# A change to a kernel

A Trainium2 kernel in raw Bass for eight cores. Each change is traced through the code before it is run; then its result is given, and at the end why.

## The inputs

From the reference program:

~~~python
D_MODEL = 1024
BATCH = 16
SEQ = 2048
DEPTH = 2
N_META = 16
BLOCK = 128
PAD_FRONT = BLOCK - N_META
ATT_HEADS = 8
ATT_KV_HEADS = 2
ATT_HEAD_DIM = 64
ATT_WIDTH = ATT_HEADS * ATT_HEAD_DIM
ATT_KV_WIDTH = ATT_KV_HEADS * ATT_HEAD_DIM
WINDOW = 128
N_BUCKETS = 32
MAX_EXACT = N_BUCKETS // 2
MAX_DISTANCE = 128
RET_HEADS = 4
RET_HEAD_DIM = 128
RET_WIDTH = RET_HEADS * RET_HEAD_DIM
ROT_BASE = 10000.0
CONV_WIDTH = 512
CONV_K = 3
N_BRANCH = 3
BRANCH_WIDTH = 512
SPLITS = (ATT_WIDTH, ATT_KV_WIDTH, ATT_KV_WIDTH, ATT_WIDTH,
          RET_WIDTH, RET_WIDTH, RET_WIDTH, RET_WIDTH,
          CONV_WIDTH, CONV_WIDTH, CONV_WIDTH, CONV_WIDTH,
          N_BRANCH * D_MODEL)
PROJ_WIDTH = 8448
RMS_EPS = 1e-6
GN_EPS = 1e-6
NEG_INF = -1e30
kernel_name = "hybrid_gated_swa_retention_shortconv"
def setup_inputs(seed: int = 0) -> dict:
    key = jax.random.key(seed)
    ks = jax.random.split(key, 10)
    f32 = jnp.float32
    x = jax.random.normal(ks[0], (BATCH, SEQ, D_MODEL), f32)
    meta_tokens = jax.random.normal(ks[1], (N_META, D_MODEL), f32)
    rel_bias = 0.1 * jax.random.normal(ks[2], (N_BUCKETS, ATT_HEADS), f32)
    norm_pre = 1.0 + 0.01 * jax.random.normal(ks[3], (DEPTH, D_MODEL), f32)
    w_in = jax.random.normal(ks[4], (DEPTH, D_MODEL, PROJ_WIDTH), f32) * (D_MODEL ** -0.5)
    conv_w = jax.random.normal(ks[5], (DEPTH, CONV_K, CONV_WIDTH), f32) * (CONV_K ** -0.5)
    attn_sinks = 0.5 * jax.random.normal(ks[6], (DEPTH, ATT_HEADS), f32)
    w_branch = jax.random.normal(ks[7], (DEPTH, N_BRANCH, BRANCH_WIDTH, D_MODEL), f32) * (BRANCH_WIDTH ** -0.5)
    w_out = jax.random.normal(ks[8], (DEPTH, D_MODEL, D_MODEL), f32) * (D_MODEL ** -0.5)
    norm_post = 1.0 + 0.01 * jax.random.normal(ks[9], (DEPTH, D_MODEL), f32)
    return {"x": x, "meta_tokens": meta_tokens, "rel_bias": rel_bias, "norm_pre": norm_pre,
            "w_in": w_in, "conv_w": conv_w, "attn_sinks": attn_sinks, "w_branch": w_branch,
            "w_out": w_out, "norm_post": norm_post}
~~~

## The kernel

This version passes the check below. Parts that the changes do not touch are left out, as marked.

~~~python
import math
from contextlib import ExitStack
import numpy as np
import concourse.bass as bass
import concourse.mybir as mybir
from concourse.bass_utils import run_bass_kernel_spmd
F32 = mybir.dt.float32
BF16 = mybir.dt.bfloat16
I32 = mybir.dt.int32
ALU = mybir.AluOpType
AF = mybir.ActivationFunctionType
AX = mybir.AxisListType
D = 1024
PW = 8448
NM = 16
NEG = -1.0e30
RMS_EPS = 1e-6
GN_EPS = 1e-6
N_CORES = 8
NB = 4
LG = [math.log1p(-(2.0 ** (-5.0 - h))) for h in range(4)]
G128 = [math.exp(128.0 * g) for g in LG]
GMETA = [math.exp((NM - 128.0) * g) for g in LG]
class Buf:
    __slots__ = ("name", "writers", "readers")
    def __init__(self, name=""):
        self.name = name
        self.writers = {}
        self.readers = {}
class DmaSem:
    def __init__(self, sem, group=False):
        self.sem = sem
        self.count = 0
        self.group = group
# ... lines 35 to 38 left out
    def __init__(self, t, b, sems=(), pool=None):
        self.t = t
        self.b = b
        self.sems = sems
        self.pool = pool
ENGS = ("pe", "act", "dve", "pool", "sp")
class Rec:
    def __init__(self):
        self.calls = []
    def matmul(self, *a, **k):
        self.calls.append(lambda e: e.matmul(*a, **k))
    def transpose(self, *a, **k):
        self.calls.append(lambda e: e.transpose(*a, **k))
    def activation(self, *a, **k):
        self.calls.append(lambda e: e.activation(*a, **k))
    def copy(self, *a, **k):
        self.calls.append(lambda e: e.copy(*a, **k))
    def tensor_copy(self, *a, **k):
        self.calls.append(lambda e: e.tensor_copy(*a, **k))
    def tensor_tensor(self, *a, **k):
        self.calls.append(lambda e: e.tensor_tensor(*a, **k))
    def tensor_scalar(self, *a, **k):
        self.calls.append(lambda e: e.tensor_scalar(*a, **k))
    def scalar_tensor_tensor(self, *a, **k):
        self.calls.append(lambda e: e.scalar_tensor_tensor(*a, **k))
    def tensor_single_scalar(self, *a, **k):
        self.calls.append(lambda e: e.tensor_single_scalar(*a, **k))
    def tensor_reduce(self, *a, **k):
        self.calls.append(lambda e: e.tensor_reduce(*a, **k))
    def bn_stats(self, *a, **k):
        self.calls.append(lambda e: e.bn_stats(*a, **k))
    def bn_aggr(self, *a, **k):
        self.calls.append(lambda e: e.bn_aggr(*a, **k))
    def memset(self, *a, **k):
        self.calls.append(lambda e: e.memset(*a, **k))
    def reciprocal(self, *a, **k):
        self.calls.append(lambda e: e.reciprocal(*a, **k))
    def dma_start(self, *a, **k):
        self.calls.append(lambda e: e.dma_start(*a, **k))
    def wait_ge(self, *a, **k):
        self.calls.append(lambda e: e.wait_ge(*a, **k))
    def play(self, e):
        for f in self.calls:
            ins = f(e)
        return ins
class Sched:
    def __init__(self):
        self.q = {e: [] for e in ENGS}
        self.seen = {e: {} for e in ENGS}
        self.ncomp = {e: 0 for e in ENGS}
    @staticmethod
    def deps(reads, writes):
        for b in reads:
            yield from b.writers.values()
        for b in writes:
            yield from b.writers.values()
            yield from b.readers.values()
    def add(self, eng, fn, reads=(), writes=(), dma=None, end=0.0):
        rec = Rec()
        fn(rec)
# ... lines 99 to 150 left out
            def body(e, ops=ops, eng=eng):
                for op in ops:
                    for d in op.waits:
                        if d.dma is not None:
                            e.wait_ge(d.dma.sem, d.dma.count if d.dma.group else d.order)
                        else:
                            e.wait_ge(sems[d.eng], d.sigval)
                    ins = op.fn(e)
                    if op.dma is not None:
                        ins.then_inc(op.dma.sem, 16)
                    elif op.signal:
                        ins.then_inc(sems[eng], 1)
# ... lines 163 to 165 left out
    def __init__(self, n=1):
        self.n = n
        self.wait = []
class Pool:
    def __init__(self, items, name):
        self.free = list(items)
        self.name = name
        self.wait = []
        for it in self.free:
            it.pool = self
class Alloc:
    __slots__ = ("pool",)
    def __init__(self, pool):
        self.pool = pool
class Req:
    __slots__ = ("alts", "reads", "writes", "pools", "dma", "slack", "nbytes")
    def __init__(self, alts, reads=(), writes=(), pools=(), dma=None, slack=None, nbytes=0):
        self.alts = alts
        self.reads = list(reads)
        self.writes = list(writes)
        self.pools = pools
        self.dma = dma
        self.slack = slack
        self.nbytes = nbytes
class Flow:
    __slots__ = ("gen", "prio", "head", "seq", "name")
    def __init__(self, gen, prio, seq, name):
        self.gen = gen
        self.prio = prio
        self.seq = seq
        self.name = name
        self.head = None
LAT = 0.12
PE_SLACK = 0.6
DMA_RATE = 240e3
DMA_LAT = 2.2
class Weaver:
    def __init__(self, S):
        self.S = S
        self.t = {e: 0.0 for e in ENGS}
        self.busy = {e: 0.0 for e in ENGS}
        self.bus = [0.0, 0.0]
        self.live = []
        self.n = 0
        self.gaps = {}
        self.open = {}
    def spawn(self, gen, prio, name=""):
        self.n += 1
        f = Flow(gen, prio, self.n, name)
        self.open[self.n] = name
        self.step(f, None)
    def hit(self, tok):
        tok.n -= 1
        if tok.n == 0:
            w, tok.wait = tok.wait, []
            for f in w:
                self.step(f, None)
    def put(self, *items):
        for it in items:
            p = it.pool
            if p.wait:
                f = p.wait.pop(0)
                self.step(f, it)
            else:
                p.free.append(it)
# ... lines 231 to 254 left out
    def avail(it):
        t = 0.0
        for d in it.b.writers.values():
            t = max(t, d.end)
        for d in it.b.readers.values():
            t = max(t, d.end)
        return t
    def pick(self, pool, k=0):
        return sorted(pool.free, key=self.avail)[k]
# ... lines 264 to 287 left out
    def run(self):
        while self.live:
# ... lines 290 to 323 left out
            w = r.writes + [it.b for it in got]
            self.S.add(eng, (lambda e, fn=fn, got=got: fn(e, *got)) if got else fn, r.reads, w, r.dma, end)
            self.step(f, got)
        if self.open:
            raise RuntimeError("flows left waiting: " + ", ".join(sorted(set(self.open.values()))))
def t_act(n, ptr=0):
    return 0.17 + n * 0.00082 + 0.08 * ptr
def t_dps(n):
    return (n + 150) / 960.0
def t_dsb(n):
    return (n + 110) / 960.0
def t_pool(n):
    return 0.1 + n * 0.0023
def t_mm(k, n):
    return k * max(0.098, n / 2230.0 + 0.003)
def t5_bucket_np(d):
    d = np.asarray(d)
    n = np.maximum(d, 0)
    nf = np.maximum(n, 1).astype(np.float32)
    large = 16 + (np.log(nf / np.float32(16)) / np.float32(math.log(128 / 16)) * np.float32(16)).astype(np.int32)
    large = np.minimum(large, 31)
    return np.where(n < 16, n, large)
def bucket_runs():
    bk = t5_bucket_np(np.arange(128))
    runs = []
    d = 16
    while d < 128:
        e = d
        while e + 1 < 128 and bk[e + 1] == bk[d]:
            e += 1
        runs.append((int(bk[d]), d, e))
        d = e + 1
    return runs
def host_consts(npos):
    half = 64
    lin = np.linspace(0.0, 1.0, half, dtype=np.float32)
    theta = (np.float32(1.0) / np.power(np.float32(10000.0), lin)).astype(np.float32)
    pos = np.arange(npos).astype(np.float32)
    ang = (pos[None, :] * theta[:, None]).astype(np.float32)
    cos = np.cos(ang).astype(np.float32)
    sin = np.sin(ang).astype(np.float32)
    rot = np.stack([np.concatenate([cos, cos], 0), np.concatenate([sin, -sin], 0)], axis=1)
    lg = np.array(LG)
    i = np.arange(128, dtype=np.float64)
    cf = np.zeros((128, 528), np.float32)
    jj = np.arange(128)[:, None]
    ii = np.arange(128)[None, :]
    for h in range(4):
        cf[:, h * 128:(h + 1) * 128] = (ii >= jj) / G128[h]
        cf[:, 512 + h] = np.exp(-i * lg[h]) * (128.0 ** -0.5)
        cf[:, 516 + h] = GN_EPS * np.exp(-2.0 * i * lg[h]) / (G128[h] ** 2)
    ident = np.eye(128, dtype=np.float32)
    return np.ascontiguousarray(rot, dtype=np.float32), cf, ident
W_TILES = [
    ("akv", [(512, 768)]), ("aq", [(0, 512)]), ("rk", [(1792, 2304)]), ("rq", [(1280, 1792)]),
    ("rv", [(2304, 2816)]), ("ag", [(768, 1280)]), ("rg", [(2816, 3328)]),
    ("cc", [(3840, 4352)]), ("cx", [(4352, 4864)]), ("cg", [(4864, 5376)]), ("cb", [(3328, 3840)]),
]
G_ORDER = (2, 0, 1)
for _d in range(8):
    W_TILES.append(("m%d" % _d, [(5376 + g * 1024 + _d * 128, 5376 + g * 1024 + (_d + 1) * 128) for g in G_ORDER]))
def tile_plan():
    plan = {}
    off = 0
    for nm, rs in W_TILES:
        n = sum(b - a for a, b in rs)
        plan[nm] = (8, n, off)
        off += 8 * 128 * n
    for q in range(4):
        plan["b%d" % q] = (12, 256, off)
        off += 12 * 128 * 256
    for h in range(2):
        plan["o%d" % h] = (8, 512, off)
        off += 8 * 128 * 512
    return plan, off
def pack_weights(w_in, w_branch, w_out):
# ... lines 400 to 402 left out
    for l in range(depth):
        for nm, rs in W_TILES:
            kc, n, off = plan[nm]
            t = np.concatenate([w_in[l][:, a:b] for a, b in rs], axis=1)
            out[l, off:off + 1024 * n] = t.reshape(8, 128, n).transpose(1, 0, 2).ravel()
        for q in range(4):
# ... lines 409 to 416 left out
def pack_conv(conv_w):
    w = np.asarray(conv_w, np.float32)
    return np.ascontiguousarray(w.reshape(w.shape[0], 3, 4, 128).transpose(3, 0, 1, 2).reshape(128, -1))
class Chunk:
    pass
def build_program(nseq=2, nblk=16, depth=2):
    nc = bass.Bass("TRN2", target_bir_lowering=False)
    S = Sched()
    W = Weaver(S)
    SL = nblk * 128
    nck = nblk // NB
    CW = NB * 128
    plan, total = tile_plan()
    def din(name, shape):
        return nc.dram_tensor(name, list(shape), F32, kind="ExternalInput").ap()
# ... lines 432 to 435 left out
    wp_h = nc.dram_tensor("w_packed", [depth, total], F32, kind="ExternalInput")
# ... lines 437 to 442 left out
    out_d = nc.dram_tensor("out", [nseq, SL, D], F32, kind="ExternalOutput").ap()
    wb_h = nc.dram_tensor("w_bf16", [depth, total], BF16)
    xs_d = nc.dram_tensor("xs", [max(depth - 1, 1), nseq, SL, D], F32).ap()
    xm_d = nc.dram_tensor("xm", [max(depth - 1, 1), NM, D], F32).ap()
    G_h = nc.dram_tensor("Gscr", [8, 128, 384], F32)
    es = ExitStack()
    with es:
        cnt = [0]
        def sb(shape, dt, name):
            cnt[0] += 1
            nm = "%s_%d" % (name, cnt[0])
            return TB(es.enter_context(nc.sbuf_tensor(nm, list(shape), dt)), Buf(nm))
        def sem(name):
            cnt[0] += 1
            return es.enter_context(nc.semaphore("%s_%d" % (name, cnt[0])))
        def dsem(name, group=False):
            return DmaSem(sem(name), group)
        def pool(n, shape, dt, name, nsem=0):
            items = [sb(shape, dt, name) for _ in range(n)]
            for it in items:
                it.sems = [dsem("d_" + name) for _ in range(nsem)]
            return Pool(items, name)
        sems = {e: sem("s_" + e) for e in ENGS}
        ps_items = []
        for k in range(8):
            ps_items.append(TB(es.enter_context(nc.psum_tensor("ps%d" % k, [128, 512], F32)), Buf("ps%d" % k)))
        PS = Pool(ps_items, "psum")
# ... lines 470 to 480 left out
        gsem = [dsem("d_g") for _ in range(2)]
        rot = sb([128, 2, CW], F32, "rot")
        rot_sem = dsem("d_rot")
        rotm = sb([128, 2, NM], F32, "rotm")
# ... lines 485 to 502 left out
        Y = sb([128, 512], F32, "Y")
# ... lines 504 to 511 left out
        f_p = pool(12, [128, 512], F32, "f")
# ... lines 513 to 607 left out
        def prev_of(c):
            if c.meta:
                return None
            return by_key[(c.l, c.s, c.k - 1)] if c.k > 0 else by_key[(c.l, None, -1)]
        def before(c):
            j = c.i - 1
            while j >= 0 and chunks[j].meta:
                j -= 1
            return chunks[j] if j >= 0 else None
        def dve(fn, n, reads, writes=(), pools=(), dur=None):
            return Req([("dve", fn, t_dps(n) if dur is None else dur)], reads, writes, pools)
        def act(fn, n, reads, writes=(), pools=(), ptr=0):
            return Req([("act", fn, t_act(n, ptr))], reads, writes, pools)
        def either(fa, fd, n, reads, writes=(), pools=(), nd=None):
            return Req([("act", fa, t_act(n)), ("dve", fd, t_dps(n if nd is None else nd))], reads, writes, pools)
        def copy_alts(out, in_, n, reads, writes, pools=()):
            return either(lambda e: e.copy(out=out, in_=in_), lambda e: e.tensor_copy(out=out, in_=in_), n, reads, writes, pools)
        def rsqrt(dst, src, tmp, rw):
# ... lines 626 to 645 left out
        def w_tok(grp, nm):
            return w_box.setdefault((grp, nm), [Tok(), None])
# ... lines 648 to 692 left out
        def w_take(gi, nm):
            box = w_tok(gi, nm)
            yield box[0]
            kc, n, off = plan[nm]
            slot = box[1]
            return slot, slot.t[:, 0:kc * n].rearrange("p (a b) -> p a b", a=kc)
        def load_x(c, b, it, s_):
            r = c.T
            if c.l == 0:
                src = meta_d if c.meta else x_d[c.s, (c.k * NB + b) * 128:(c.k * NB + b + 1) * 128, :]
                rd = []
            else:
                src = xm_d[c.l - 1] if c.meta else xs_d[c.l - 1, c.s, (c.k * NB + b) * 128:(c.k * NB + b + 1) * 128, :]
                pc = by_key[(c.l - 1, c.s, c.k)]
                rd = [pc.stored[b]]
            return Req([("sp", lambda e: e.dma_start(out=it.t[0:r, :], in_=src), 0.0)], rd, [it.b], dma=s_, nbytes=r * 4096)
        def norm_flow():
            lay = -1
            for c in chunks:
                if c.l != lay:
                    lay = c.l
                    yield Req([("sp", lambda e, l=lay: e.dma_start(out=gpre.t[:], in_=npre_d[l:l + 1, :].broadcast_to([128, D])), 0.0)],
                              [], [gpre.b], dma=gsem[0], nbytes=1 << 19)
                    yield dve(lambda e: e.tensor_scalar(out=gpre.t[:], in0=gpre.t[:], scalar1=32.0, scalar2=None, op0=ALU.mult),
                              1024, [gpre.b], [gpre.b])
                c.hT = yield Alloc(hTm_p if c.meta else hT_p)
                r = c.T
                for b0 in range(0, c.nb, 2):
# ... lines 721 to 732 left out
                    for j in range(nbb):
                        hh = yield Alloc(h_p)
                        hs.append(hh)
                        yield act(lambda e, j=j, hh=hh: e.activation(out=hh.t[0:r, :], in_=xs[j].t[0:r, :], func=AF.Square,
                                                                   accum_out=st.t[0:r, j:j + 1]),
                                  1250, [xs[j].b], [hh.b, st.b])
                    yield dve(lambda e: e.tensor_scalar(out=st.t[0:r, 2:2 + nbb], in0=st.t[0:r, 0:nbb], scalar1=1024.0 * RMS_EPS,
                                                        scalar2=None, op0=ALU.add), 2, [st.b], [st.b], dur=0.16)
                    yield from rsqrt(st.t[0:r, 4:4 + nbb], st.t[0:r, 2:2 + nbb], tmp, [st.b])
                    for j in range(nbb):
                        hh = hs[j]
                        yield dve(lambda e, j=j, hh=hh: e.scalar_tensor_tensor(
                            out=hh.t[0:r, :], in0=xs[j].t[0:r, :], scalar=st.t[0:r, 4 + j:5 + j], in1=gpre.t[0:r, :],
                            op0=ALU.mult, op1=ALU.mult), 1100, [xs[j].b, st.b, gpre.b], [hh.b])
                        W.put(xs[j])
                        W.spawn(norm_out(c, bs[j], hh), 2, "norm_out")
                    W.put(st, tmp)
        def norm_out(c, b, hh):
            r = c.T
            def fn(e, ps):
                v = ps.t.bitcast(BF16)
                for k in range(8):
                    ins = e.transpose(out=v[:, k * r:(k + 1) * r], in_=hh.t[0:r, k * 128:(k + 1) * 128],
                                      identity=ident.t[0:r, 0:r])
                return ins
            (ps,) = yield Req([("pe", fn, t_mm(8, 128))], [hh.b, ident.b], pools=(PS,))
            W.put(hh)
            src = ps.t.bitcast(BF16)[:, 0:8 * r].rearrange("p (a b) -> p a b", a=8)
            yield copy_alts(c.hT.t[:, :, b * 128:b * 128 + r], src, 8 * r, [ps.b], [c.hT.b])
            W.put(ps)
            W.hit(c.hT_ok)
        def proj(c, slot, wv, col):
            def fn(e, ps):
                for k in range(8):
                    ins = e.matmul(ps.t[:, 0:c.W], lhsT=wv[:, k, col:col + 128], rhs=c.hT.t[:, k, 0:c.W],
                                   start=(k == 0), stop=(k == 7))
                return ins
            return Req([("pe", fn, t_mm(8, c.W))], [slot.b, c.hT.b], pools=(PS,), slack=0.15)
        def proj_tok(c, slot, wv, b, c0, n, o0, ps):
            r = c.T
            def fn(e):
                for k in range(8):
                    ins = e.matmul(ps.t[0:r, o0:o0 + n], lhsT=c.hT.t[:, k, b * 128:b * 128 + r], rhs=wv[:, k, c0:c0 + n],
                                   start=(k == 0), stop=(k == 7))
                return ins
            return fn
        def ev_q(c, ct, ps):
            yield act(lambda e: e.activation(out=c.qT.t[:, ct, 0:c.W], in_=ps.t[:, 0:c.W], func=AF.Copy, scale=0.125),
                      c.W, [ps.b], [c.qT.b])
            W.put(ps)
            W.hit(c.q_ok)
        def ev_k(c, ps):
            yield c.carried
            dst = kTm if c.meta else kT
            o = 0 if c.meta else 128
            n = c.W
            yield copy_alts(dst.t[:, 0, o:o + n], ps.t[:, 0:n], n, [ps.b], [dst.b])
            W.hit(c.kv_ok)
            yield copy_alts(dst.t[64:128, 1, o:o + n], ps.t[0:64, 0:n], n, [ps.b], [dst.b])
            W.hit(c.kv_ok)
            yield copy_alts(dst.t[0:64, 1, o:o + n], ps.t[64:128, 0:n], n, [ps.b], [dst.b])
            W.hit(c.kv_ok)
            W.put(ps)
        def ev_v(c, ps):
            yield c.carried
            r = c.T
            dst = Vxm if c.meta else Vx
            o = 0 if c.meta else 1
            yield act(lambda e: e.copy(out=dst.t[0:r, o:o + c.nb, :, 0:64],
                                       in_=ps.t[0:r, 0:c.nb * 128].rearrange("p (a b c) -> p a b c", a=c.nb, b=2)),
                      c.nb * 128, [ps.b], [dst.b])
            W.put(ps)
            W.hit(c.kv_ok)
        def carry(c):
            pc = prev_of(c)
            bc = before(c)
            if bc is not None:
                yield bc.S_done
                yield bc.PV_done
            yield pc.kv_ok
            if pc.meta:
                yield Req([("pool", lambda e: e.tensor_copy(out=kT.t[:, :, 128 - NM:128], in_=kTm.t[:]), 0.2)], [kTm.b], [kT.b])
                yield Req([("pool", lambda e: e.tensor_copy(out=Vx.t[0:NM, 0, :, :], in_=Vxm.t[:, 0, :, :]), 0.3)], [Vxm.b], [Vx.b])
            else:
                yield Req([("pool", lambda e: e.tensor_copy(out=kT.t[:, :, 0:128], in_=kT.t[:, :, CW:CW + 128]), 0.4)], [kT.b], [kT.b])
                yield Req([("pool", lambda e: e.tensor_copy(out=Vx.t[:, 0, :, :], in_=Vx.t[:, NB, :, :]), 0.3)], [Vx.b], [Vx.b])
            W.hit(c.carried)
            W.hit(c.kv_ok)
        def ev_rot(c, h, ps, dst, tok):
            tb = rotm if c.meta else rot
            n = c.W
            yield c.rot_ok
            (A,) = yield dve(lambda e, A: e.tensor_tensor(out=A.t[:, 0:n], in0=ps.t[:, 0:n], in1=tb.t[:, 0, 0:n], op=ALU.mult),
                             n, [ps.b, tb.b], pools=(f_p,))
            (B,) = yield dve(lambda e, B: e.tensor_tensor(out=B.t[64:128, 0:n], in0=ps.t[0:64, 0:n], in1=tb.t[0:64, 1, 0:n], op=ALU.mult),
                             n, [ps.b, tb.b], pools=(f_p,))
            yield dve(lambda e: e.tensor_tensor(out=B.t[0:64, 0:n], in0=ps.t[64:128, 0:n], in1=tb.t[64:128, 1, 0:n], op=ALU.mult),
                      n, [ps.b, tb.b], [B.b])
            W.put(ps)
            W.hit(c.rot_done)
            yield Req([("pool", lambda e: e.tensor_tensor(out=dst.t[:, h, 0:n], in0=A.t[:, 0:n], in1=B.t[:, 0:n], op=ALU.add),
                        t_pool(n))], [A.b, B.b], [dst.b])
            W.put(A, B)
            W.hit(tok)
        def ev_rv(c, b, ps):
            r = c.T
            yield dve(lambda e: e.tensor_tensor(out=c.V.t[0:r, b, :].rearrange("p (h c) -> p h c", h=4),
                                                in0=ps.t[0:r, :].rearrange("p (h c) -> p h c", h=4),
                                                in1=gk_tok[0:r].unsqueeze(2).broadcast_to([r, 4, 128]), op=ALU.mult),
                      512, [ps.b, cf.b], [c.V.b])
            W.put(ps)
            W.hit(c.rv_ok)
        def ev_gate(c, ct, ps, dst, tok):
            n = c.W
            (t,) = yield act(lambda e, t: e.activation(out=t.t[:, 0:n], in_=ps.t[:, 0:n], func=AF.Tanh, scale=0.5), n,
                             [ps.b], pools=(f_p,))
            yield dve(lambda e: e.scalar_tensor_tensor(out=dst.t[:, ct, 0:n], in0=t.t[:, 0:n], scalar=1.0, in1=ps.t[:, 0:n],
                                                       op0=ALU.add, op1=ALU.mult), n, [t.b, ps.b], [dst.b])
            W.put(ps, t)
            W.hit(tok)
        def ev_cc(c, ct, ps):
            n = c.W
            (t,) = yield act(lambda e, t: e.copy(out=t.t[:, 0:n], in_=ps.t[:, 0:n]), n, [ps.b], pools=(cc_p,))
            W.put(ps)
            c.ccs[ct] = t
            W.hit(c.cc_ok[ct])
        def ev_cx(c, ct, ps):
            n = c.W
            uu = um if c.meta else u
            yield c.cc_ok[ct]
            yield c.halo_ok
            t = c.ccs[ct]
            yield dve(lambda e: e.tensor_tensor(out=uu.t[:, ct, 2:2 + n], in0=ps.t[:, 0:n], in1=t.t[:, 0:n], op=ALU.mult), n,
                      [ps.b, t.b], [uu.b])
            W.put(ps, t)
# ... lines 868 to 871 left out
            (t0,) = yield Req([("pool", lambda e, t0: e.tensor_scalar(out=t0.t[:, 0:n], in0=uu.t[:, ct, 0:n], scalar1=wc[:, 0, :],
                                                                  scalar2=None, op0=ALU.mult), t_pool(n) * 0.6)],
                              [uu.b, wcv.b], pools=(f_p,))
            yield dve(lambda e: e.scalar_tensor_tensor(out=t0.t[:, 0:n], in0=uu.t[:, ct, 1:1 + n], scalar=wc[:, 1, :],
                                                       in1=t0.t[:, 0:n], op0=ALU.mult, op1=ALU.add), n, [uu.b, t0.b, wcv.b], [t0.b])
            yield dve(lambda e: e.scalar_tensor_tensor(out=t0.t[:, 0:n], in0=uu.t[:, ct, 2:2 + n], scalar=wc[:, 2, :],
                                                       in1=t0.t[:, 0:n], op0=ALU.mult, op1=ALU.add), n, [uu.b, t0.b, wcv.b], [t0.b])
            W.hit(c.u_done)
            yield c.gc_ok[ct]
            yield Req([("pool", lambda e: e.tensor_tensor(out=c.cga.t[:, ct, 0:n], in0=t0.t[:, 0:n], in1=c.cga.t[:, ct, 0:n], op=ALU.mult),
                        t_pool(n))], [t0.b, c.cga.b], [c.cga.b])
            W.put(t0)
            W.hit(c.br_ok[2])
# ... lines 885 to 898 left out
        def ev_cb(c, ct, ps):
            n = c.W
            yield c.cg_ok
            yield dve(lambda e: e.tensor_tensor(out=c.cga.t[:, ct, 0:n], in0=ps.t[:, 0:n], in1=c.cga.t[:, ct, 0:n], op=ALU.mult), n,
                      [ps.b, c.cga.b], [c.cga.b])
            W.put(ps)
            W.hit(c.gc_ok[ct])
        def ev_tm(c, d, g, ps):
            n = c.W
            (t,) = yield act(lambda e, t: e.activation(out=t.t[:, 0:n], in_=ps.t[:, 0:n], func=AF.Tanh, scale=0.5), n,
                             [ps.b], pools=(tm_p,))
            W.put(ps)
            c.tm[(d, g)] = t
            W.hit(c.tm_ok[(d, g)])
        def load_rot(c):
            bc = before(c)
            if c.meta:
                W.hit(c.rot_ok)
                return
            if bc is not None:
                yield bc.rot_done
            p0 = NM + c.k * CW
            yield Req([("sp", lambda e: e.dma_start(out=rot.t[:], in_=rot_d[:, :, p0:p0 + CW]), 0.0)], [], [rot.b], dma=rot_sem,
                      nbytes=1 << 19)
            W.hit(c.rot_ok)
# ... lines 924 to 1048 left out
            def fn(e, ps):
                v = ps.t.bitcast(BF16)
                for k in range(4):
                    ins = e.transpose(out=v[:, k * r:(k + 1) * r], in_=ya.t[0:r, k * 128:(k + 1) * 128], identity=ident.t[0:r, 0:r])
                return ins
# ... lines 1054 to 1060 left out
        def attn_half(c, b, g, ya, done):
# ... lines 1062 to 1073 left out
            p = yield Alloc(p_p)
            def fn(e, s0, s1):
                sc = (s0, s1)
                for cc in range(2):
                    for hh in range(2):
                        p0 = hh * 64
                        sl = g if hh == 0 else 1 - g
                        ins = e.matmul(sc[hh].t[0:r, cc * 256:cc * 256 + nk],
                                       lhsT=c.qT.t[p0:p0 + 64, 2 * g + cc, b * 128:b * 128 + r],
                                       rhs=kv.t[p0:p0 + 64, sl, k0:k0 + nk], start=True, stop=True)
                return ins
# ... lines 1085 to 1113 left out
            def fnt(e, ps):
                v = ps.t.bitcast(BF16)
                for j in range(4):
                    for i, (o, n, _, _) in enumerate(kbs):
                        q = 2 * j + i
                        ins = e.transpose(out=v[0:n, q * 128:q * 128 + r], in_=p.t[0:r, j, o:o + n], identity=ident.t[0:r, 0:r])
                return ins
# ... lines 1121 to 1131 left out
            def fnv(e, ps):
                for j in range(4):
                    for i, (o, n, vt, vs) in enumerate(kbs):
                        ins = e.matmul(ps.t[0:r, j * 65:(j + 1) * 65], lhsT=pT.t[0:n, 2 * j + i, 0:r], rhs=vt.t[0:n, vs, g, :],
                                       start=(i == 0), stop=(i == len(kbs) - 1))
                return ins
# ... lines 1138 to 1144 left out
            yield dve(lambda e: e.tensor_tensor(out=ya.t[0:r, g * 256:(g + 1) * 256].rearrange("p (g c) -> p g c", g=4),
                                                in0=ov[:, :, 0:64],
                                                in1=st.t[0:r, 16:20].unsqueeze(2).broadcast_to([r, 4, 64]), op=ALU.mult),
                      256, [ps.b, st.b], [ya.b])
            W.put(ps, st)
            W.hit(done)
        def ret_free(c):
            c.ret_n -= 1
            if c.ret_n == 0:
                W.put(c.krT, *([] if c.meta else [c.V]))
                if c.full:
                    W.put(c.qrT)
        def ret_state(c):
# ... lines 1158 to 1168 left out
            for b in range(c.nb):
# ... lines 1170 to 1173 left out
                def fn(e, ps, b=b):
                    v = ps.t.bitcast(BF16)
                    for h in range(4):
                        ins = e.transpose(out=v[0:r, h * 128:(h + 1) * 128], in_=c.krT.t[:, h, b * 128:b * 128 + r], identity=ident.t[:])
                    return ins
                (ps,) = yield Req([("pe", fn, t_mm(4, 128))], [c.krT.b, ident.b], pools=(PS,))
                kt = yield Alloc(kt_p)
                yield copy_alts(kt.t[0:r, :], ps.t.bitcast(BF16)[0:r, 0:512], 512, [ps.b], [kt.b])
                W.put(ps)
                def fn2(e, ps, b=b):
                    for h in range(4):
                        sl = slice(h * 128, (h + 1) * 128)
                        ins = e.matmul(ps.t[:, sl], lhsT=kt.t[0:r, sl], rhs=c.V.t[0:r, b, sl], start=True, stop=True)
                    return ins
# ... lines 1188 to 1190 left out
                if c.meta:
                    for h in range(4):
                        sl = slice(h * 128, (h + 1) * 128)
                        yield dve(lambda e, h=h, sl=sl: e.tensor_scalar(out=Ym.t[:, sl], in0=ps.t[:, sl], scalar1=GMETA[h], scalar2=None,
                                                                        op0=ALU.mult), 128, [ps.b], [Ym.b])
                    W.put(ps)
                    yield act(lambda e: e.copy(out=Ybm.t[:], in_=Ym.t[:]), 512, [Ym.b], [Ybm.b])
                    continue
                src = Ym if (c.k == 0 and b == 0) else Y
                for h in range(4):
                    sl = slice(h * 128, (h + 1) * 128)
                    yield dve(lambda e, h=h, sl=sl, src=src: e.scalar_tensor_tensor(
                        out=Y.t[:, sl], in0=src.t[:, sl], scalar=G128[h], in1=ps.t[:, sl], op0=ALU.mult, op1=ALU.add),
                        128, [ps.b, src.b], [Y.b])
                W.put(ps)
                (yb,) = yield act(lambda e, yb: e.copy(out=yb.t[:], in_=Y.t[:]), 512, [Y.b], pools=(Yb_p,))
                c.Yb[b + 1] = yb
                W.hit(c.Yb_ok[b + 1])
            W.hit(c.Y_done)
        def ret_out(c):
# ... lines 1211 to 1213 left out
            st = yield Alloc(sm_p)
            mv = yield Alloc(sm_p)
            fin = Tok(c.nb)
            osb = {}
# ... lines 1218 to 1223 left out
            yield dve(lambda e: e.tensor_tensor(
                out=mv.t[0:r, 0:n].rearrange("p (a b) -> p a b", b=4), in0=var.rearrange("p (a b) c -> p a (b c)", b=4),
                in1=epsT[0:r].unsqueeze(1).broadcast_to([r, c.nb, 4]), op=ALU.add), n, [st.b, cf.b], [mv.b], dur=0.18)
            tmp = yield Alloc(sm_p)
            yield from rsqrt(mv.t[0:r, 16:16 + n], mv.t[0:r, 0:n], tmp, [mv.b])
            W.put(tmp)
            left = Tok(c.nb)
            for b in range(c.nb):
                W.spawn(ret_fin(c, b, osb[b], st, mv, left), 0, "ret_fin")
            yield left
            W.put(st, mv)
        def ret_block(c, b, st, osb, fin):
            r = c.T
            def fn(e, ps):
                for h in range(4):
                    ins = e.matmul(ps.t[0:r, h * 128:h * 128 + r], lhsT=c.krT.t[:, h, b * 128:b * 128 + r],
                                   rhs=c.qrT.t[:, h, b * 128:b * 128 + r], start=True, stop=True)
                return ins
# ... lines 1242 to 1245 left out
            yield dve(lambda e: e.tensor_tensor(out=iv, in0=pv, in1=maskT[0:r].rearrange("p (h c) -> p h c", h=4)[:, :, 0:r],
                                                op=ALU.mult), 512, [ps.b, cf.b], [iT.b])
            W.put(ps)
            cross = not c.meta
            yb = None
            if cross:
                yield c.Yb_ok[b]
                yb = c.Yb[b]
            def fn2(e, ps):
                for h in range(4):
                    sl = slice(h * 128, (h + 1) * 128)
                    ins = e.matmul(ps.t[0:r, sl], lhsT=iT.t[0:r, h * 128:h * 128 + r], rhs=c.V.t[0:r, b, sl], start=True, stop=not cross)
                    if cross:
                        ins = e.matmul(ps.t[0:r, sl], lhsT=c.qrT.t[:, h, b * 128:b * 128 + r], rhs=yb.t[:, sl], start=False, stop=True)
                return ins
            (ps,) = yield Req([("pe", fn2, t_mm(8, 128))], [iT.b, c.V.b, c.qrT.b] + ([yb.b] if cross else []), pools=(PS,))
            W.put(iT)
            if cross and yb is not Ybm:
                W.put(yb)
            ret_free(c)
            (o,) = yield act(lambda e, o: e.copy(out=o.t[0:r, :], in_=ps.t[0:r, :]), 512, [ps.b], pools=(f_p,))
            W.put(ps)
            osb[b] = o
            bn = yield Alloc(sm_p)
            for h in range(4):
                yield dve(lambda e, h=h: e.bn_stats(out=bn.t[0:r, h * 6:(h + 1) * 6], in_=o.t[0:r, h * 128:(h + 1) * 128]), 128,
                          [o.b], [bn.b])
            for h in range(4):
                k = (b * 4 + h) * 2
                yield dve(lambda e, h=h, k=k: e.bn_aggr(out=st.t[0:r, k:k + 2], in_=bn.t[0:r, h * 6:(h + 1) * 6]), 6,
                          [bn.b], [st.b], dur=0.18)
            W.put(bn)
            W.hit(fin)
        def ret_fin(c, b, o, st, mv, left):
            r = c.T
            yr = yield Alloc(y_p)
            for h in range(4):
                k = b * 4 + h
                yield dve(lambda e, h=h, k=k: e.tensor_scalar(
                    out=yr.t[0:r, h * 128:(h + 1) * 128], in0=o.t[0:r, h * 128:(h + 1) * 128],
                    scalar1=st.t[0:r, 2 * k:2 * k + 1], scalar2=mv.t[0:r, 16 + k:17 + k], op0=ALU.subtract, op1=ALU.mult),
                    64, [o.b, st.b, mv.b], [yr.b])
            W.put(o)
            W.hit(left)
            yield c.rg_ok
            def fn(e, ps):
                v = ps.t.bitcast(BF16)
                for k in range(4):
                    ins = e.transpose(out=v[:, k * r:(k + 1) * r], in_=yr.t[0:r, k * 128:(k + 1) * 128], identity=ident.t[0:r, 0:r])
                return ins
            (ps,) = yield Req([("pe", fn, t_mm(4, 128))], [yr.b, ident.b], pools=(PS,))
            W.put(yr)
            src = ps.t.bitcast(BF16)[:, 0:4 * r].rearrange("p (a b) -> p a b", a=4)
            dst = c.srg.t[:, :, b * 128:b * 128 + r]
            yield dve(lambda e: e.tensor_tensor(out=dst, in0=src, in1=dst, op=ALU.mult), 4 * r, [ps.b, c.srg.b], [c.srg.b])
            W.put(ps)
            W.hit(c.br_ok[1])
        def mix(c, d, g, ps, pg, ok):
            n = c.W
            tm = c.tm[(d, g)]
            (x,) = yield dve(lambda e, x: e.scalar_tensor_tensor(out=x.t[:, 0:n], in0=tm.t[:, 0:n], scalar=1.0, in1=ps.t[:, 0:n],
                                                                 op0=ALU.add, op1=ALU.mult), n, [tm.b, ps.b], pools=(f_p,))
            W.put(ps, tm)
            pg[g] = x
            W.hit(ok)
        def mix_sum(c, d, pg, ok2, ok3):
            n = c.W
            a, b, e_ = G_ORDER
            yield ok2
            yield Req([("pool", lambda e: e.tensor_tensor(out=pg[a].t[:, 0:n], in0=pg[a].t[:, 0:n], in1=pg[b].t[:, 0:n], op=ALU.add),
                        t_pool(n))], [pg[a].b, pg[b].b], [pg[a].b])
            W.put(pg[b])
            yield ok3
            dst = c.mx[d // 4].t[:, d % 4, 0:n]
            yield Req([("pool", lambda e: e.tensor_tensor(out=dst, in0=pg[a].t[:, 0:n], in1=pg[e_].t[:, 0:n], op=ALU.add),
                        t_pool(n))], [pg[a].b, pg[e_].b], [c.mx[d // 4].b])
            W.put(pg[a], pg[e_])
            W.hit(c.mx_ok)
        def load_gpost():
            for l in range(depth):
                if l:
                    yield gp_free[l - 1]
                yield Req([("sp", lambda e: e.dma_start(out=gpost.t[:], in_=npost_d[l:l + 1, :].broadcast_to([128, D])), 0.0)],
                          [], [gpost.b], dma=gsem[1], nbytes=1 << 19)
                yield dve(lambda e: e.tensor_scalar(out=gpost.t[:], in0=gpost.t[:], scalar1=32.0, scalar2=None, op0=ALU.mult),
                          1024, [gpost.b], [gpost.b])
                W.hit(gp_ok[l])
# ... lines 1333 to 1351 left out
                                def fn(e, ps, c=c, g=g, br=br, dd=dd, wv=wv):
                                    for k in range(4):
                                        ins = e.matmul(ps.t[:, 0:c.W], lhsT=wv[:, 4 * g + k, dd * 128:(dd + 1) * 128],
                                                       rhs=br.t[:, k, 0:c.W], start=(k == 0), stop=(k == 3))
                                    return ins
# ... lines 1357 to 1374 left out
                                def fn(e, ps, c=c, b=b, wv=wv):
                                    for k in range(8):
                                        ins = e.matmul(ps.t[0:c.T, :], lhsT=c.mx[k // 4].t[:, k % 4, b * 128:b * 128 + c.T],
                                                       rhs=wv[:, k, :], start=(k == 0), stop=(k == 7))
                                    return ins
# ... lines 1380 to 1384 left out
        def mix_both(c, d, g, ps, pg, ok2, ok3, i):
            yield from mix(c, d, g, ps, pg, ok3)
            if i < 2:
                W.hit(ok2)
        def out_ev(c, ps, sq, j, half, zs, ev):
            r = c.T
            (z,) = yield copy_alts_f(ps, r)
            zs[(j, half)] = z
            yield act(lambda e: e.activation(out=ps.t[0:r, :], in_=ps.t[0:r, :], func=AF.Square,
                                             accum_out=sq.t[0:r, 2 * j + half:2 * j + half + 1]), 740, [ps.b], [ps.b, sq.b])
            W.put(ps)
            W.hit(ev)
        def copy_alts_f(ps, r):
            return Req([("act", lambda e, z: e.copy(out=z.t[0:r, :], in_=ps.t[0:r, :]), t_act(512)),
                        ("dve", lambda e, z: e.tensor_copy(out=z.t[0:r, :], in_=ps.t[0:r, :]), t_dps(512))], [ps.b], [], (f_p,))
        def out_fin(c, bs, sq, zs, ev):
            r = c.T
# ... lines 1402 to 1404 left out
            yield dve(lambda e: e.scalar_tensor_tensor(out=sq.t[0:r, 4:4 + nbb].unsqueeze(2), in0=sv[:, :, 0:1],
                                                       scalar=16.0 * 1024.0 * RMS_EPS, in1=sv[:, :, 1:2], op0=ALU.add, op1=ALU.add),
                      4, [sq.b], [sq.b], dur=0.16)
            tmp = yield Alloc(sm_p)
# ... lines 1409 to 1411 left out
            for j, b in enumerate(bs):
                xr = yield Alloc(x_p)
                yield load_x(c, b, xr, xr.sems[0])
                for half in range(2):
                    z = zs[(j, half)]
                    hs = slice(half * 512, (half + 1) * 512)
                    yield dve(lambda e, z=z, j=j, hs=hs: e.scalar_tensor_tensor(
                        out=z.t[0:r, :], in0=z.t[0:r, :], scalar=sq.t[0:r, 8 + j:9 + j], in1=gpost.t[0:r, hs],
                        op0=ALU.mult, op1=ALU.mult), 512, [z.b, sq.b, gpost.b], [z.b])
                    yield Req([("pool", lambda e, z=z, hs=hs, xr=xr: e.tensor_tensor(out=xr.t[0:r, hs], in0=z.t[0:r, :], in1=xr.t[0:r, hs],
                                                                              op=ALU.add), t_pool(512)),
                               ("dve", lambda e, z=z, hs=hs, xr=xr: e.tensor_tensor(out=xr.t[0:r, hs], in0=z.t[0:r, :], in1=xr.t[0:r, hs],
                                                                             op=ALU.add), t_dsb(512) + 0.4)], [z.b, xr.b], [xr.b])
# ... lines 1425 to 1451 left out
        LAST[0] = W
        S.add("sp", lambda e: e.wait_ge(sems["sp"], 0), reads=out_bs)
        SBUF_LEFT[0] = nc.sbuf_bytes_remaining
        with nc.allow_non_contiguous_dma(reason="small constant loads"):
# ... lines 1456 to 1458 left out
_CACHE = {}
SBUF_LEFT = [0]
LAST = [None]
def _get_program(key):
    if key not in _CACHE:
        _CACHE[key] = build_program(*key)
    return _CACHE[key]
def kernel(x, meta_tokens, rel_bias, norm_pre, w_in, conv_w, attn_sinks, w_branch, w_out, norm_post):
    x = np.ascontiguousarray(np.asarray(x, dtype=np.float32))
    B, SL, _ = x.shape
# ... lines 1469 to 1471 left out
    rot, cf, ident = host_consts(NM + SL)
# ... lines 1473 to 1490 left out
~~~

## The check

Each version is built for the chip and then run in the instruction-level simulator with its race detector on. The run must end, and the outputs must be finite and agree with the reference within bounds. A version can fail by a data race, a semaphore race, a deadlock, NaN or inf, wrong values, a read of memory that it has not written, or a refusal by the build. The simulator fills memory that was never written with NaN and refuses most reads of bytes that still belong to an earlier tile.

## Change 1, to the kernel above

~~~diff
--- before.py
+++ after.py
@@ -362,7 +362,7 @@
     ang = (pos[None, :] * theta[:, None]).astype(np.float32)
     cos = np.cos(ang).astype(np.float32)
     sin = np.sin(ang).astype(np.float32)
-    rot = np.stack([np.concatenate([cos, cos], 0), np.concatenate([sin, -sin], 0)], axis=1)
+    rot = np.stack([np.concatenate([cos, cos], 0), np.concatenate([-sin, sin], 0)], axis=1)
     lg = np.array(LG)
     i = np.arange(128, dtype=np.float64)
     cf = np.zeros((128, 528), np.float32)
@@ -818,20 +818,26 @@
                 yield Req([("pool", lambda e: e.tensor_copy(out=Vx.t[:, 0, :, :], in_=Vx.t[:, NB, :, :]), 0.3)], [Vx.b], [Vx.b])
             W.hit(c.carried)
             W.hit(c.kv_ok)
+        def copy_alts_p(d0, s0, ps, n):
+            return act(lambda e, B: e.copy(out=B.t[d0:d0 + 64, 0:n], in_=ps.t[s0:s0 + 64, 0:n]), n, [ps.b], [], (f_p,))
+        def copy_alts_q(B, d0, s0, ps, n):
+            return act(lambda e: e.copy(out=B.t[d0:d0 + 64, 0:n], in_=ps.t[s0:s0 + 64, 0:n]), n, [ps.b], [B.b])
         def ev_rot(c, h, ps, dst, tok):
             tb = rotm if c.meta else rot
             n = c.W
             yield c.rot_ok
+            (B,) = yield copy_alts_p(64, 0, ps, n)
+            yield copy_alts_q(B, 0, 64, ps, n)
             (A,) = yield dve(lambda e, A: e.tensor_tensor(out=A.t[:, 0:n], in0=ps.t[:, 0:n], in1=tb.t[:, 0, 0:n], op=ALU.mult),
                              n, [ps.b, tb.b], pools=(f_p,))
-            (B,) = yield dve(lambda e, B: e.tensor_tensor(out=B.t[64:128, 0:n], in0=ps.t[0:64, 0:n], in1=tb.t[0:64, 1, 0:n], op=ALU.mult),
-                             n, [ps.b, tb.b], pools=(f_p,))
-            yield dve(lambda e: e.tensor_tensor(out=B.t[0:64, 0:n], in0=ps.t[64:128, 0:n], in1=tb.t[64:128, 1, 0:n], op=ALU.mult),
-                      n, [ps.b, tb.b], [B.b])
             W.put(ps)
+            yield Req([("pool", lambda e: e.tensor_tensor(out=B.t[:, 0:n], in0=B.t[:, 0:n], in1=tb.t[:, 1, 0:n], op=ALU.mult),
+                        t_pool(n))], [B.b, tb.b], [B.b])
             W.hit(c.rot_done)
             yield Req([("pool", lambda e: e.tensor_tensor(out=dst.t[:, h, 0:n], in0=A.t[:, 0:n], in1=B.t[:, 0:n], op=ALU.add),
-                        t_pool(n))], [A.b, B.b], [dst.b])
+                        t_pool(n)),
+                       ("dve", lambda e: e.tensor_tensor(out=dst.t[:, h, 0:n], in0=A.t[:, 0:n], in1=B.t[:, 0:n], op=ALU.add),
+                        t_dsb(n) + 0.9)], [A.b, B.b], [dst.b])
             W.put(A, B)
             W.hit(tok)
         def ev_rv(c, b, ps):
@@ -1281,10 +1287,11 @@
             yr = yield Alloc(y_p)
             for h in range(4):
                 k = b * 4 + h
-                yield dve(lambda e, h=h, k=k: e.tensor_scalar(
-                    out=yr.t[0:r, h * 128:(h + 1) * 128], in0=o.t[0:r, h * 128:(h + 1) * 128],
-                    scalar1=st.t[0:r, 2 * k:2 * k + 1], scalar2=mv.t[0:r, 16 + k:17 + k], op0=ALU.subtract, op1=ALU.mult),
-                    64, [o.b, st.b, mv.b], [yr.b])
+                def gn(e):
+                    e.tensor_scalar(out=yr.t[0:r, h * 128:(h + 1) * 128], in0=o.t[0:r, h * 128:(h + 1) * 128],
+                                    scalar1=st.t[0:r, 2 * k:2 * k + 1], scalar2=mv.t[0:r, 16 + k:17 + k],
+                                    op0=ALU.subtract, op1=ALU.mult)
+                yield Req([("pool", gn, 0.5), ("dve", gn, 0.4 + 0.4)], [o.b, st.b, mv.b], [yr.b])
             W.put(o)
             W.hit(left)
             yield c.rg_ok
~~~

### Trace

1. The hunks, in order.
- `host_consts`: plane 1 of `rot` goes from `[sin, -sin]` to `[-sin, sin]`; it feeds `rot` `[128, 2, 512]` and `rotm` `[128, 2, 16]`.
- New helpers `copy_alts_p` and `copy_alts_q`: ScalarE copies of 64 partitions from `ps` (PSUM) into an `f_p` tile `B`.
- `ev_rot`: `B` is taken first and filled by those copies, then `A` on VectorE, then `W.put(ps)`. A GpSimd multiply of `B` by `tb.t[:, 1, 0:n]` comes before `W.hit(c.rot_done)`. The final add gains a VectorE alternative.
- `ret_fin`: the group-norm `tensor_scalar` becomes `gn`, with "pool" and "dve" alternatives; it touches `o`, `st`, `mv`, `yr`.

2. Does the sign flip match the new order of swap and multiply? Write x for `ps`, s for sin.
- Old: `B[64:128] = x[0:64] * tb[0:64, 1]` = x_lo · s, and `B[0:64] = x[64:128] * tb[64:128, 1]` = x_hi · (−s). The table was indexed by the source partition.
- New: `copy_alts_p(64, 0, ps, n)` gives `B[64:128] = x_lo`, and `copy_alts_q(B, 0, 64, ps, n)` gives `B[0:64] = x_hi`. The multiply indexes the table by the destination partition.
- New table rows 0 to 63 hold −s, so `B[0:64]` = −x_hi · s. Rows 64 to 127 hold +s, so `B[64:128]` = x_lo · s.
Both halves equal the old values in fp32. The loads of `rotm` and the packing of `rot` in `kernel` are left out; the shape of the host array is the same.

3. Is all of `B` written before the multiply reads it? For a normal chunk n = 512, for a meta chunk n = 16. The two copies cover partitions 64 to 127 and 0 to 63 over columns `0:n`, and the multiply reads `B.t[:, 0:n]`. The first copy is recorded as a writer through `w = r.writes + [it.b for it in got]`, the second through `[B.b]`. The multiply lists `[B.b, tb.b]` as reads, so `deps` yields the ScalarE writer. No unwritten byte is read.

4. Do the helper signatures fit `act(fn, n, reads, writes, pools)`? `copy_alts_p` passes `[]` and `(f_p,)` positionally, and its lambda takes `(e, B)`, which fits `fn(e, *got)`. `copy_alts_q` has no pool and takes `(e)`. The operands start at partitions 0 and 64, the same shift that `ev_k` builds with `dst.t[64:128, 1, ...]` from `ps.t[0:64, ...]`; the source is fp32 PSUM read by ScalarE and the destination fp32 SBUF, both element-aligned.

5. Can ScalarE and VectorE read one PSUM bank at once? The Trainium skill, "PSUM — Partial Sum Buffer", states that two engines in the same bank and quadrant collide even when both only read. The copy `copy_alts_q` reads `ps[64:128]` on ScalarE and the next request reads `ps[:, 0:n]` on VectorE. Both list `ps.b` only under reads, and `deps` yields only `b.writers` for reads, so the printed lines give no wait between them. `Req` carries a `pools` field and the bodies of `add`, `est` and `run` are left out, so any special handling of PSUM reads is not visible. This overlap stays open as a possible conflict. The release is sound: `W.put(ps)` follows all three readers, and the next matmul's write takes `b.readers` as dependencies.

6. Is `rot` reloaded too early? `load_rot` waits `bc.rot_done`, then issues a DMA with writes `[rot.b]`. The hit comes after the GpSimd multiply, the last reader of `tb`, has been added with `tb.b` among its reads. The number of hits per `ev_rot` is still one. The DMA therefore depends on both the VectorE and the GpSimd readers.

7. Are the GpSimd operands legal? The Trainium skill, "GPSIMD Engine Reference", says this engine has no PSUM access. The multiply uses `B` and `tb`, both SBUF. `gn` uses `o` (from `f_p`), `st`, `mv` (from `sm_p`) and `yr` (from `y_p`), none of them PSUM. Each works on the same partitions in and out, so no core reads another core's output. The VectorE add has two SBUF inputs that both start at partition 0. `f_p` demand stays at two tiles per `ev_rot`; `B` is held longer and the allocation order is swapped, with 12 slots. A stuck flow would raise a `RuntimeError` at build; the printed lines show no cycle.

8. Does `gn` capture stale `h` and `k`? It has no default arguments, so it reads them when called. `ret_fin` is a generator suspended at the `yield` of trip h until the request is served. `run` calls `self.S.add(...)` before `self.step(f, got)`, and `add` calls `fn(rec)` at once. `Rec.tensor_scalar(self, *a, **k)` receives access patterns that are already evaluated.
- b = 0, h = 0: k = 0, columns 0:128, `st[0:1]`, `mv[16:17]`.
- b = 0, h = 1: k = 1, columns 128:256, `st[2:3]`, `mv[17:18]`.
- b = 2, h = 1: k = 9, columns 128:256, `st[18:19]`, `mv[25:26]`.
- b = 3, h = 3: k = 15, columns 384:512, `st[30:31]`, `mv[31:32]`.
These are the old indices. Each spawned `ret_fin` has its own frame, so blocks do not share `h`.

9. `gn` returns nothing: does `ins.then_inc` meet `None`? `fn(rec)` discards the return value, and every `Rec` method that records a call itself returns nothing. `play` runs `ins = f(e)` on the stored lambda, which returns the real instruction. The `return ins` of the matmul helpers is likewise `None` under `Rec`, so the emitted instruction has to come from `play`; the lines that bind `op.fn` are left out.

10. Are the four writes of `yr` ordered before the transpose when they land on two engines? Each lists `[yr.b]` as written, so each depends on the earlier writers, and the transposes read `yr.b`. `writers` is a dictionary whose key is set in the omitted part of `add`; with either keying the chain of write dependencies reaches all four. `W.put(o)` and `W.hit(left)` follow the four requests, which are recorded as readers of `o`, `st` and `mv`, so the next owners wait for them. `st` is written by `bn_aggr` and `mv` by `rsqrt` before the spawn.

11. Weighing. The arithmetic is unchanged (step 2), `B` is fully written (step 3), and the closure and the missing return close in steps 8 and 9. No fault is certain from the printed lines. The riskiest new access is the ScalarE read of `ps` next to the VectorE read of the same bank, which only omitted scheduler lines could order; the reuse side is closed by `W.put(ps)` after all three readers. Second in risk is a build refusal of the GpSimd `tensor_scalar` with two pointer scalars, on which the Trainium skill does not say. The forecast is a pass, with a bank conflict as the likeliest alternative.

Verdict before the run: it passes the check (chance of passing: 70 in 100).

### Result

The version failed with a data race.

~~~text
PsumBankConflict: PSUM bank conflict (core 0): Activation READ(ps0) and the earlier DVE READ(ps0) both use PSUM bank 0, partitions 0-31, and nothing orders them: the earlier instruction is DVE instruction #89 and engine Activation is only synchronized with DVE instructions through #87.
Prior Instruction I-26130 : DVE TensorTensor out=[dt.float32@f_114_set:[[512, 128], [1, 16]]] in=[dt.float32@ps0_set:[[512, 128], [1, 16]], dt.float32@rotm_18_set:[[32, 128], [1, 16]]] op=AluOpType.mult  update:S[s_dve_3]++1
Current Instruction I-20357 : ACT TensorCopy out=[dt.float32@f_113_set+32768:[[512, 64], [1, 16]]] in=[dt.float32@ps0_set:[[512, 64], [1, 16]]]  update:S[s_act_2]++1
~~~

## Trying a fix

Step 5 left this open. DVE #89 is the `A` multiply reading `ps0` into `f_114`; the Activation copy into `f_113` at offset 32768 is `copy_alts_p`'s, synchronized only through #87. The VectorE read needs a dependency on both copies; listing `ps.b` as written, as `out_ev` does, supplies it.

~~~diff
--- before.py
+++ after.py
@@ -830,5 +830,5 @@
             yield copy_alts_q(B, 0, 64, ps, n)
             (A,) = yield dve(lambda e, A: e.tensor_tensor(out=A.t[:, 0:n], in0=ps.t[:, 0:n], in1=tb.t[:, 0, 0:n], op=ALU.mult),
-                             n, [ps.b, tb.b], pools=(f_p,))
+                             n, [ps.b, tb.b], [ps.b], pools=(f_p,))
             W.put(ps)
             yield Req([("pool", lambda e: e.tensor_tensor(out=B.t[:, 0:n], in0=B.t[:, 0:n], in1=tb.t[:, 1, 0:n], op=ALU.mult),
~~~

With `ps.b` among the writes, `deps` yields the ScalarE readers, so VectorE waits until both copies of the bank are done; the next matmul still follows the VectorE access. No tile or count is added. The changed estimates may reorder flows and hold `f_p` tiles differently. A fault in the GpSimd `gn` or in the left-out scheduler could still be hidden behind the first one, but nothing printed shows one, so a pass is likely. Chance of passing: 86 in 100.

The patched version passed the check.

The pass confirms that ordering the VectorE multiply behind the ScalarE copies removes the conflict and that nothing else in change 1 fails the check; the patched version was not run on a chip. The patch cures the fault: it adds a wait of VectorE for the ScalarE reads. The part of `add` that records readers and keeps or drops waits is left out, so that this wait is emitted rests on the pass. It gives up the overlap of those reads within one `ps` tile. The swap on ScalarE and the GpSimd multiply stay.

## Why change 1 failed

Two engines in one PSUM bank and quadrant collide, read against read included, as the message shows and the Trainium skill, "PSUM — Partial Sum Buffer", states. In the passing kernel all three readers of `ps` in `ev_rot` ran on VectorE. A chip would be exposed too: the skill measures the error `PSUM_COLLISION` and wrong read data when such reads overlap in time.

The trace in hindsight. Step 5 found the fault: "the printed lines give no wait between them". It then set the finding aside with "any special handling of PSUM reads is not visible", and step 11 said "No fault is certain from the printed lines" and forecast a pass. That assumed a guard in omitted lines. The printed code pointed the other way. `deps` has no case for PSUM, and the call `self.S.add(...)` in `run` passes `r.reads` unchanged and adds only the newly allocated tiles to the writes.

The printed two-engine readers have a chain: through another buffer, `t.b` in `ev_gate` and `dst.b` in `ev_k`, or through `ps.b` listed as written, in `out_ev`. The new copies write `B`, which the VectorE multiply never lists. The closure that step 11 cited, `W.put(ps)`, guards reuse only. The indices of step 8 and the signs of step 2 recount correctly. The second risk, `gn` on GpSimd, stands unchanged in the patched version, which passed.

To carry over. When a change moves one reader of a PSUM tile to another engine under a scheduler that orders reads only after writers, look for a dependency between the ScalarE and VectorE reads themselves. If both list the bank only as read, touch a common quadrant of it, and no chain of dependencies through other buffers or instructions orders one after the other, expect a bank conflict.
